# A change to a kernel

A Trainium2 kernel in raw Bass. Each change is traced through the code before it is run; then its result is given, and at the end why.

## The inputs

From the reference program:

~~~python
D_MODEL = 1024
BATCH = 1
SEQ = 512
DEPTH = 1
CHUNK = 64
N_LEFT_CHUNKS = 8
BAND = (N_LEFT_CHUNKS + 1) * CHUNK
D_MIX = D_MODEL
D_ATTN = D_MIX // 2
HEAD_DIM = 64
N_HEADS = D_ATTN // HEAD_DIM
D_POOL = D_MIX - D_ATTN
POOL_WINDOWS = (2, 4, 8, 16)
N_POOL_GROUPS = len(POOL_WINDOWS)
POOL_GROUP_DIM = D_POOL // N_POOL_GROUPS
REL_CLIP = 128
N_REL = 2 * REL_CLIP + 1
D_FF = 2816
D_IN = 3 * D_ATTN + D_POOL
EPS = 1e-6
NEG_INF = -1e30
N_DIFF_HEADS = 4
DIFF_HEAD_DIM = 64
DIFF_V_DIM = 2 * DIFF_HEAD_DIM
DIFF_WIDTH = N_DIFF_HEADS * DIFF_V_DIM
N_MLSTM_HEADS = 4
MLSTM_QK_DIM = 64
MLSTM_V_DIM = 128
MLSTM_WIDTH = N_MLSTM_HEADS * MLSTM_V_DIM
MIX_WIDTH = DIFF_WIDTH + MLSTM_WIDTH
CONV_WIDTH = 4
Q_BLOCK = 128
D_FF_2 = 4 * D_MODEL
ROPE_THETA = 10000.0
IN_WIDTH = sum(IN_SIZES)
IN_OFFSETS = tuple(int(o) for o in np.cumsum(IN_SIZES)[:-1])
CONV_CH = 2 * N_MLSTM_HEADS * MLSTM_QK_DIM
_drawn_inputs = setup_inputs
def setup_inputs(seed=0):
    out = dict(first_inputs(seed))
    for name, value in second_inputs(seed + 1).items():
        if name != "x":
            out[name + "_2"] = value
    return out
def setup_inputs(seed=0):
    import zlib
    import numpy as np
    out = dict(_drawn_inputs(seed))
    spreads = {}
    factors = {'q_norm': 4.405, 'k_norm': 4.821, 'conv_b_2': 8.0, 'b_igate_2': 8.0, 'lambda_k2_2': 6.17}
    for name, (base, spread) in spreads.items():
        noise = np.random.default_rng([zlib.crc32(name.encode()), seed]).standard_normal(out[name].shape)
        drawn = base * np.exp(spread * noise) if base else spread * noise
        out[name] = __import__('jax').numpy.asarray(drawn.astype(out[name].dtype))
    for name, factor in factors.items():
        out[name] = (out[name] * factor).astype(out[name].dtype)
    return out
~~~

## The kernel

This version passes the check below. Parts that the changes do not touch are left out, as marked.

~~~python
from contextlib import ExitStack
import numpy as np
import concourse.bass as bass
from concourse import mybir
ALU = mybir.AluOpType
ACT = mybir.ActivationFunctionType
F32 = mybir.dt.float32
F32R = mybir.dt.float32r
P = 128
S = 512
TT = S // P
D = 1024
DT = D // P
EPS = 1e-6
BIG = 1e30
N_REL, REL_ROW = 257, 384
# ... lines 17 to 20 left out
DH = 4
# ... lines 22 to 27 left out
RING = 4
# ... lines 29 to 81 left out
HID, NHID = numbered([("f1_up0", HALF), ("f1_up1", FT - HALF), ("f2_up0", HALF), ("f2_up1", FT - HALF),
                      ("f3_up0", HALF), ("f3_up1", HALF)])
GEN, _ = numbered([("f1", 8), ("m1", 8), ("f2", 8), ("m2", 8), ("f3", 32)])
X_NEW, _ = numbered([("input", 8), ("f2", 8), ("post", 4)])
X_ORDER = (0, 1, 6, 7, 3, 2, 4, 5)
X_TURNED, _ = numbered([("input", 8), ("m2", 8)])
TOKEN_SQ, _ = numbered([("input", 4), ("mix", 8), ("x", 4), ("out", 8)])
TOKEN_STD, _ = numbered([("mix", 4), ("out", 4)])
F3_ORDER = (0, 4, 1, 5, 2, 6, 3, 7)
SQ, _ = numbered([("m1", 8), ("f2", 8), ("m2", 16)])
SPREAD, _ = numbered([("f1", 1), ("m1", 1), ("f2", 1), ("m2", 1)])
NORM = {n: i for i, n in enumerate(["m1", "f2", "m2"])}
GAINS = ["ffn1_norm", "mix_norm", "ffn2_norm", "final_norm", "norm_mix_pre_2", "norm_mlp_pre_2"]
def build(nc, t):
    with ExitStack() as ctx:
        def sb(name, shape, dt=F32, stack=ctx):
            return stack.enter_context(nc.sbuf_tensor(name, shape, dt))
        def sem(name):
            return ctx.enter_context(nc.semaphore(name))
        with ExitStack() as s:
            x = sb("x", [P, DT, S], F32, s)
        x_low = sb("x_low", [P, DT, S], F32R)
        part = []
# ... lines 105 to 111 stand in the diff
            with ExitStack() as s:
                w_raw.append(sb(f"w_raw{r}", [P, 1024], F32, s))
            w_low.append(sb(f"w_low{r}", [P, 1024], F32R))
        w_high = [sb(f"w_high{r}", [P, 1024], F32R) for r in range(RING)]
        const = sb("const", [P, C_ALL])
        gains = sb("gains", [P, len(GAINS), DT])
        ones_r = sb("ones_r", [P, P], F32R)
        rstd = sb("rstd", [P, S])
        sq = sb("sq", [P, 2, S])
        sq_sum = sb("sq_sum", [P, 2, S])
        std_col = sb("std_col", [P, 2 * TT])
        r_col = sb("r_col", [P, 4 * TT])
        eps_col = sb("eps_col", [P, 1])
        head_std = sb("head_std", [P, TT * 2 * HEADS])
        head_rstd = sb("head_rstd", [P, TT * 2 * HEADS])
        mix_ss = sb("mix_ss", [P, 2, TT])
        mix_std = sb("mix_std", [P, TT])
        mix_r = sb("mix_r", [P, TT])
        pre_ss = sb("pre_ss", [P, TT])
        pre_q = sb("pre_q", [P, 2, TT])
        out_ss = sb("out_ss", [P, 2, TT])
        out_std = sb("out_std", [P, TT])
# ... lines 134 to 204 left out
        x_tok = over[2][:, 0:8, :].rearrange("p a b -> p (a b)").rearrange("p (t d) -> p t d", t=TT)
        qk_raw = over[2][:, 8:16, :]
        by_token = lambda a: a.rearrange("p a b -> p (a b)").rearrange("p (t d) -> p t d", t=TT)
        mixed = by_token(over[2][:, 0:8, :])
        x_turn = by_token(over[2][:, 8:16, :])
# ... lines 210 to 215 left out
        def turn_bank(t, n):
            return bank[(2, 4, 6, 4)[t] + n // 4][:, n % 4 * P:(n % 4 + 1) * P]
        def f3_half(t, c):
            return over[1][:, (12 if c else 4) + t, :]
        def f3_out(t, c):
            return over[1][:, (8 if c else 0) + t, :]
        def f3_in(k):
            return (part[1][:, k, :], part[1][:, 8 + k, :]) if k < 4 else (f3_rest[:, k - 4, :], f3_rest[:, k, :])
        def out2_bank(c, t):
            return bank[(6, 7, 1, 0)[t] if c else t]
        def f3_bank(c, t):
            return bank[(RES["f3_dn0"] + t) % BANKS if c else 4 + t]
        o_diff = over[1][:, 4:8, :]
        mqk_raw = x[:, 0:4, :]
        gate_o = x[:, 0:4, :]
        mv_raw = x[:, 4:8, :]
        plain = over[2][:, 8:13, :].rearrange("p a b -> p (a b)").rearrange("p (b n) -> p b n", n=P)
        def pool_bank(j):
            return bank[3 + j]
        def plain_unit(c, q):
            first, step = (15 - 5 * q, 6) if c else (q + 1, 5)
            return plain[:, first:first + step * q + 1:step, :]
# ... lines 238 to 243 stand in the diff
        def num_bank(h, j):
            return (6, 7, 1)[(2 * h + j // 2) % 3]
        bank = [ctx.enter_context(nc.psum_tensor(f"bank{i}", [P, S], F32)) for i in range(8)]
        landed = [sem(f"landed{r}") for r in range(RING)]
        x_in = [sem(f"x_in{c}") for c in range(4)]
        ident_in, const_in = sem("ident_in"), sem("const_in")
        small_in, rel_in = sem("small_in"), sem("rel_in")
        bias_in = [sem(f"bias_in{n}") for n in range(4)]
        rel_padded, rel_stored, rel_repeated, bias_cleared = sem("rel_padded"), sem("rel_stored"), sem("rel_repeated"), sem("bias_cleared")
        consts_made, small_made = sem("consts_made"), sem("small_made")
        w_hi, w_lo, w_used = sem("w_hi"), sem("w_lo"), sem("w_used")
        acc_ready, acc_free = sem("acc_ready"), sem("acc_free")
        x_new, xt_hi, xt_lo = sem("x_new"), sem("xt_hi"), sem("xt_lo")
        sq_ready, sq_added = sem("sq_ready"), sem("sq_added")
        stat_ready, std_ready, rcol_ready, recip_ready = sem("stat_ready"), sem("std_ready"), sem("rcol_ready"), sem("recip_ready")
        bc_ready, rstd_ready = sem("bc_ready"), sem("rstd_ready")
        z_ready, s_ready, t_ready, hid_hi, hid_done = sem("z_ready"), sem("s_ready"), sem("t_ready"), sem("hid_hi"), sem("hid_done")
        ev_hi = sem("ev_hi")
        v1 = sem("dve_step")
        pool_step = sem("pool_step")
        gate_in, gain_in, lam_made, lam_summed = sem("gate_in"), sem("gain_in"), sem("lam_products_ready"), sem("lam_summed")
        pads_zero = sem("pads_zero")
# ... lines 266 to 348 left out
        out_stored, x_spilled, y_final = sem("out_stored"), sem("x_spilled"), sem("out_part_ready")
# ... lines 350 to 355 left out
            "qk_full_ready"))
        h_turned, h_rows_hi, h_rows_lo = sem("head_rstd_turned"), sem("head_rows_hi"), sem("head_rows_lo")
        e_rturned, e_rows_hi, e_rows_lo = sem("d_rstd_turned"), sem("d_rows_hi"), sem("d_rows_lo")
        select_made, select4_made = sem("head_select_made"), sem("select4_made")
        a_score, a_biased, a_exp, a_turned, a_thi, a_tlo, a_weighed, a_ohi, a_olo = (sem(n) for n in (
            "scores_ready", "scores_biased", "exp_ready", "probs_turned", "turned_hi",
            "turned_lo", "values_weighed", "head_out_hi", "head_out_lo"))
        a_recip, a_spread, a_spread_out, a_normed = sem("sums_inverted"), sem("inverses_spread"), sem("inverses_copied"), sem("head_out_normed")
        far_copied = sem("far_copied")
        pool_done, pd_hi, pd_lo = sem("pooled"), sem("pooled_hi"), sem("pooled_lo")
        x_scaled = sem("x_scaled")
        g_abs, g_exp, g_ln, g_rows, g_turn, g_cols = (sem(n) for n in (
            "gate_abs", "gate_exp", "gate_ln", "gate_rows_ready", "gate_turned", "gate_cols_ready"))
        rope_in_sem = sem("rope_tables_in")
        rows_filled = sem("rows_filled")
        tables_scaled = sem("rope_tables_scaled")
        r_perm, r_cos = [sem("rope_swapped0"), sem("rope_swapped1")], sem("rope_cos_ready")
        r_full = sem("rope_ready")
        e_score, e_biased, e_exp, e_prob, e_turned, e_kept, e_out, e_sq, e_copied, e_stat, e_var, e_std, e_rec, e_bc, e_full, e_hi, e_lo = (
            sem("d_" + n) for n in ("scores_ready", "scores_masked", "exp_ready", "probs_ready", "probs_turned",
                                    "turned_kept", "out_ready", "sq_ready", "out_copied", "stat_added",
                                    "variance_ready", "std_ready", "rstd_ready", "bc_ready", "normed", "normed_hi", "normed_lo"))
# ... lines 378 to 383 stand in the diff
                                    "normed", "normed_hi", "normed_lo"))
        block = ctx.enter_context(nc.Block())
        @block.sync
        def _(sp):
            sp.dma_start(const[:, 0:P], t["const"][:, 0:P]).then_inc(ident_in, 16)
            for c in range(4):
                cols = slice(2 * P * c, 2 * P * (c + 1))
                sp.dma_start(x_tok[:, :, cols], t["x"][0].rearrange("(t p) d -> p t d", p=P)[:, :, cols]).then_inc(x_in[c], 16)
                if c == 0:
                    fetch(sp, 0, w_dram["ffn1_w_gate"][:, :, 0:P])
            fetch(sp, 1, w_dram["ffn1_w_up"][:, :, 0:P])
            sp_up(sp, "f1_up0", ("ffn1_w_gate", "ffn1_w_up"), 0, HALF)
            sp_down(sp, "f1_dn0", "ffn1_w_down", 0, HALF)
            sp_up(sp, "f1_up1", ("ffn1_w_gate", "ffn1_w_up"), HALF, FT - HALF)
            sp_down(sp, "f1_dn1", "ffn1_w_down", HALF, FT - HALF)
            sp_cols(sp, "qk", "w_in", 8, 0)
            sp_rows(sp, "v", "w_in", S * 2)
            for j in range(4):
                fetch(sp, BLK["u"] + j, w_dram["w_in"][:, :, 3 * S + (3 - j) * P:3 * S + (4 - j) * P])
            fetch(sp, BLK["poolw"], t["pool_w"][0].rearrange("g c d -> c g d"))
            sp_cols(sp, "out1", "w_out", 8, 0)
            sp.wait_ge(qk_full_ready, 8)
# ... lines 406 to 416 left out
            def swap_halves(i):
                sp.wait_ge(acc_free, RES["dqk"] + i + 1)
                if i >= 2:
                    sp.wait_ge(r_full, i - 1)
# ... lines 421 to 432 left out
            def row(name):
                src = t[name][0].copy()
                return bass.AP(src.tensor, src.offset, [[0, P], [1, D]])
            sp.wait_ge(r_full, 8)
# ... lines 437 to 439 left out
            sp.wait_ge(e_biased, 8 * DH)
# ... lines 441 to 456 left out
        def _(act):
            def load(dst, src):
                SMALL.append(1)
# ... lines 460 to 478 left out
            def load_smalls(n):
# ... lines 480 to 484 left out
                if n == 1:
                    act.wait_ge(rel_stored, 16)
                    one = rel_pad_dram[0:1, 0:1].copy()
                    act.dma_start(rel_rep_dram, bass.AP(one.tensor, one.offset, [[0, P], [1, HEADS * REL_ROW]])).then_inc(rel_repeated, 16)
            def split_hi(b, it=None, step=0):
# ... lines 490 to 500 left out
                for piece in block_parts(b, it):
                    last = act.copy(piece(w_high[b % RING]), piece(w_raw[b % RING]))
                last.then_inc(w_hi, 1)
# ... lines 504 to 518 left out
            def norm_copy(name, dst, extra=0):
                act.wait_ge(bc_ready, SPREAD[name] + 1 + extra)
                act.copy(dst[:], bank[5][:]).then_inc(rstd_ready, 1)
            def up(name, dst, gated, head=None):
                per = 2 if gated else 4
                tiles = FT - HALF if (gated and name.endswith("1")) else HALF
                def turn(it):
                    for j in range(per):
# ... lines 527 to 547 left out
                        act.copy(dst[:, bass.ds(idx, 1), :] if it is not None else dst[:, idx, :],
# ... lines 549 to 583 left out
            def ffn(f, hid):
# ... lines 585 to 587 left out
                def each(n):
                    if f == 1 and n == 0:
                        act.wait_ge(small_in, 16 * len(SMALL))
                        act.wait_ge(const_in, 16)
                        act.copy(ones_r[:], CI(C_ONES)).then_inc(ev_hi, 1)
# ... lines 593 to 603 left out
            def bias_load(h):
                if h >= 4:
                    act.wait_ge(a_biased, 2 * TT * (h // 2 - 1))
                for row0, width in ((0, 192), (64, 256)):
                    at = REL_ROW * h + P - 1 - row0
                    first = rel_rep_dram[row0:row0 + 1, at:at + 1].copy()
# ... lines 610 to 617 left out
            for i in range(8):
# ... lines 619 to 621 left out
                if i == 3:
                    act.copy(head_select[:], const[:, C_HROW:C_HROW + 2 * S]).then_inc(select_made, 1)
# ... lines 624 to 633 left out
            act.copy(head_rows[0:2 * HEADS, :], bank[5][0:2 * HEADS, :]).then_inc(h_rows_hi, 1)
# ... lines 635 to 643 left out
            def a_turned_even(w):
# ... lines 645 to 648 left out
                act.copy(plain_unit(0, q), bank[6][:, 0:(q + 1) * P].rearrange("p (k n) -> p k n", n=P)).then_inc(a_thi, 1)
            def d_keep_turned(w):
# ... lines 651 to 654 left out
                act.copy(plain_unit(h % 2, q),
                         bank[6 + w % 2][:, 0:(q + 1) * P].rearrange("p (k n) -> p k n", n=P)).then_inc(e_kept, 1)
            def pooled_hi(j):
                act.wait_ge(pool_done, j + 1)
                act.copy(part[1][:, 4 + j, :], u_pad[:, 3 - j, PAD:]).then_inc(pd_hi, 1)
            def a_spread_copy(p):
# ... lines 661 to 663 left out
                act.copy(a_bc[:, p % 2, :], bank[2][:]).then_inc(a_spread_out, 1)
            def a_pair_hi(p):
                act.wait_ge(a_normed, p + 1)
                act.copy(part[1][:, p, :], a_full[:, p % 2, :]).then_inc(a_ohi, 1)
# ... lines 668 to 703 left out
            def x_copy(g):
                t_, half = divmod(g, 2)
                act.wait_ge(x_turned, X_TURNED["m2"] + g + 1)
                act.activation(x_turn[:, t_, half * S:(half + 1) * S], bank[4 + half][:], ACT.Identity,
                               scale=r_col[:, t_:t_ + 1]).then_inc(x_kept, 1)
                if half:
                    act.wait_ge(x_kept, g + 1)
                    act.dma_start(x_spill[:, t_, :], x_turn[:, t_, :]).then_inc(x_spilled, 16)
            act.wait_ge(x_new, X_NEW["f2"] + DT)
            split_hi(BLK["gate"] + AHEAD)
            split_hi(BLK["dqk"] + AHEAD)
            act.copy(select4[:], const[:, C_SEL4:C_SEL4 + TT * P]).then_inc(select4_made, 1)
            norm_std("m2")
            act.wait_ge(rcol_ready, 1)
            act.activation(std_col[:, TT:2 * TT], r_col[:, 3 * TT:4 * TT], ACT.Sqrt, scale=1.0 / D, bias=eps_col[:]).then_inc(std_ready, 1)
            norm_copy("m2", rstd)
            act.wait_ge(acc_free, RES["gate"] + 1)
            act.activation(scan[:, 2, :], scan[:, 1, :], ACT.Abs, bias=gate_b[0:MH, 1:2]).then_inc(g_abs, 1)
            act.wait_ge(g_abs, 1)
            act.activation(scan[:, 2, 0:S], scan[:, 2, 0:S], ACT.Exp, scale=-1.0).then_inc(g_exp, 1)
            act.wait_ge(g_exp, 1)
            act.activation(scan[:, 2, 0:S], scan[:, 2, 0:S], ACT.Ln, bias=1.0).then_inc(g_ln, 1)
            def rope_in(i):
                act.wait_ge(acc_ready, RES["dqk"] + i + 1)
                if i >= 4:
# ... lines 729 to 747 stand in the diff
                               scale=r_col[:, TT + i:TT + i + 1]).then_inc(acc_free, 1)
            def d_expo(u):
                n = (u // 2 % TT + 1) * P
                act.wait_ge(e_biased, u + 1)
                if u >= 6:
                    act.wait_ge(e_turned, u // 2 - 2)
                act.activation(d_p[:, u % 6, 0:n], d_s[:, u % 2, 0:n], ACT.Exp, scale=-1.0,
                               bias=d_min[:, u:u + 1], accum_out=d_sum[:, u:u + 1]).then_inc(e_exp, 1)
            def d_square(h):
                act.wait_ge(e_out, h + 1)
                if h >= 2:
                    act.wait_ge(e_stat, h - 1)
                act.activation(sq[:, h % 2, :], bank[h % 2][:], ACT.Square).then_inc(e_sq, 1)
                act.copy(o_diff[:, h, :], bank[h % 2][:]).then_inc(e_copied, 1)
            def value_raw(k):
                act.wait_ge(acc_ready, RES["mv"] + k + 1)
                act.activation(mv_raw[:, k, :], bank[3][:], ACT.Identity, scale=r_col[:, TT + k:TT + k + 1]).then_inc(acc_free, 1)
            def m_expo(u):
                h, k = divmod(u, TT)
                act.wait_ge(m_diag, h + 1)
                if u >= 3:
                    act.wait_ge(m_prod, u - 2)
                last = act.activation(m_e[:, u % 3, 0:P], m_dm[:, h % 2, k, :], ACT.Exp, bias=a_col[:, k, h:h + 1])
                if k < TT - 1:
                    last = act.activation(m_e[:, u % 3, P:S - k * P], bank[0][:, (k + 1) * P:], ACT.Exp, bias=a_col[:, k, h:h + 1])
                last.then_inc(m_exp, 1)
            def conv_hi(i):
                act.wait_ge(c_act, i + 1)
                act.wait_ge(e_score, 8 * (i + 1))
                act.activation(part[1][:, 8 + i, :], c_acc[:, i, :], ACT.Copy, scale=0.0625 if i < 2 else 0.5).then_inc(c_hi, 1)
            def value_copy(k):
                if k == 0:
                    act.wait_ge(e_out, DH)
                act.wait_ge(acc_free, RES["mv"] + k + 1)
                act.copy(mv_plain[:, k, :, 0:P], mv_raw[:, k, :].rearrange("p (h c) -> p h c", h=MH)).then_inc(mv_ready, 1)
            act.wait_ge(x_spilled, 16 * TT)
            for w in range(4 * DH + 8):
# ... lines 785 to 788 left out
                if w < 4 * DH:
# ... lines 790 to 793 left out
                if 2 <= w < 4 * DH + 2:
# ... lines 795 to 823 left out
            def d_normed_hi(h):
                act.wait_ge(e_full, h + 1)
                act.copy(part[1][:, 4 + h, :], d_full[:, h % 2, :]).then_inc(e_hi, 1)
            for u in range(MH * TT + 5):
# ... lines 828 to 831 left out
                if u == 1:
                    act.wait_ge(e_var, 1)
                    act.activation(head_std[:, 0:TT * DH], head_std[:, 0:TT * DH], ACT.Sqrt).then_inc(e_std, 1)
                if u == 4:
                    act.wait_ge(e_rturned, 1)
                    act.copy(rstd_rows[0:DH, :], bank[2][0:DH, :]).then_inc(e_rows_hi, 1)
# ... lines 838 to 924 left out
        def _(dve):
# ... lines 926 to 930 left out
            def split_lo(b, it=None, step=0):
# ... lines 932 to 937 left out
                for piece in block_parts(b, it):
                    last = dve.tensor_tensor(piece(w_low[b % RING]), piece(w_raw[b % RING]), piece(w_high[b % RING]).bitcast(F32),
                                             ALU.subtract)
                last.then_inc(w_lo, 1)
# ... lines 942 to 944 left out
            def residual_lo(gen, n, g, dst):
                dve.wait_ge(xt_hi, GEN[gen] + n + 1)
                dve.scalar_tensor_tensor(dst[:, 8 + n, :], x[:, n, :], gains[:, g, n:n + 1], dst[:, n, :].bitcast(F32),
                                         ALU.mult, ALU.subtract).then_inc(xt_lo, 1)
# ... lines 949 to 956 left out
            def up(name, dst, gated, head=None):
                per = 2 if gated else 4
                tiles = FT - HALF if (gated and name.endswith("1")) else HALF
                def turn(it):
                    for j in range(per):
# ... lines 962 to 988 left out
                        dve.tensor_tensor(low_of(dst, place, idx, it), ff_t[:, j % 2, :], place.bitcast(F32), ALU.subtract).then_inc(hid_done, 1)
# ... lines 990 to 1012 left out
            for n in range(DT):
                dve.wait_ge(xt_hi, GEN["f1"] + n + 1)
                dve.scalar_tensor_tensor(part[0][:, 8 + n, :], x_bank(n)[:], gains[:, 0, n:n + 1], part[0][:, n, :].bitcast(F32),
                                         ALU.mult, ALU.subtract).then_inc(xt_lo, 1)
# ... lines 1017 to 1024 left out
            def pad_rows():
# ... lines 1026 to 1030 left out
                last = rel_rows[:, N_REL - 1:N_REL].copy()
                backwards = bass.AP(last.tensor, last.offset, [list(last.ap[0]), [-1, N_REL]])
                dve.tensor_scalar(rel_back[:, REL_ROW - N_REL:], backwards, far[:], -1.0, ALU.subtract, ALU.mult).then_inc(rel_padded, 1)
# ... lines 1034 to 1037 left out
            def small_products():
                dve.wait_ge(small_in, 16 * len(SMALL))
                for i in range(2):
                    last = dve.tensor_tensor(lam_pr[0:64, i:i + 1], lam_in[0:64, 2 * i:2 * i + 1],
                                             lam_in[0:64, 2 * i + 1:2 * i + 2], ALU.mult)
                last.then_inc(lam_made, 1)
# ... lines 1044 to 1046 left out
            def lam_finish():
                dve.wait_ge(ev_hi, 3)
                link(dve.tensor_tensor(neg_lam[:], lam_ex[:, 1:2], lam_ex[:, 0:1], ALU.subtract))
# ... lines 1050 to 1085 left out
            dve.tensor_tensor(head_rows[32:32 + 2 * HEADS, :], bank[5][0:2 * HEADS, :], head_rows[0:2 * HEADS, :].bitcast(F32),
                              ALU.subtract).then_inc(h_rows_lo, 1)
            for i in range(8):
# ... lines 1089 to 1091 left out
                dve.scalar_tensor_tensor(over[1][:, i, :], qk_raw[:, i, :], qk_gain[:, i // 4:i // 4 + 1],
                                         bank[6 + i % 2][:], ALU.mult, ALU.mult).then_inc(qk_full_ready, 1)
            for i in range(TT):
                acc = result(RES["v"] + i)
                dve.tensor_scalar(over[2][:, i, :], acc[:], r_col[:, i:i + 1], None, ALU.mult).then_inc(acc_free, 1)
# ... lines 1097 to 1123 left out
            def a_pair_lo(p):
                dve.wait_ge(a_ohi, p + 1)
                dve.tensor_tensor(part[1][:, 8 + p, :], a_full[:, p % 2, :], part[1][:, p, :].bitcast(F32), ALU.subtract).then_inc(a_olo, 1)
            def pooled_lo(j):
                dve.wait_ge(pd_hi, j + 1)
                dve.tensor_tensor(part[1][:, 12 + j, :], u_pad[:, 3 - j, PAD:], part[1][:, 4 + j, :].bitcast(F32),
                                  ALU.subtract).then_inc(pd_lo, 1)
# ... lines 1131 to 1154 left out
            def pool_out_lo(j):
# ... lines 1156 to 1158 left out
                dve.scalar_tensor_tensor(part[1][:, 12 + j, :], pool_bank(j)[:], pool_gain[:, g:g + 1], part[1][:, 4 + j, :].bitcast(F32),
                                         ALU.mult, ALU.subtract).then_inc(acc_free, 1)
# ... lines 1161 to 1199 left out
            def gate_rows(part_):
                if part_ == 0:
                    dve.wait_ge(g_ln, 1)
                    dve.wait_ge(rows_filled, 1)
                    link(dve.tensor_tensor(logf, logf, scan[:, 2, :], ALU.subtract))
                    link(dve.tensor_tensor_scan(f_sum, logf, const[0:MH, C_SEL4:C_SEL4 + S], 0.0, ALU.add, ALU.min))
                if part_ == 1:
                    link(dve.scalar_tensor_tensor(a_row, i_raw, gate_b[0:MH, 0:1], f_sum, ALU.add, ALU.subtract))
                    link(dve.tensor_tensor_scan(m_row, a_row, a_row, 0.0, ALU.max, ALU.max))
                if part_ == 2:
                    link(dve.tensor_scalar(max_rows[0:MH, :], m_row, -1.0, None, ALU.mult))
                    link(dve.scalar_tensor_tensor(max_rows[32:32 + MH, :], m_row, -1.0, max_rows[0:MH, :].bitcast(F32), ALU.mult, ALU.subtract))
                if part_ == 3:
                    dve.tensor_tensor(f_sum, f_sum, m_row, ALU.add).then_inc(g_rows, 1)
            dve.wait_ge(rope_in_sem, 16)
            tables = const[:, C_COS:C_COS + 2 * S].rearrange("p (a n) -> p a n", a=2)
            dve.tensor_tensor(tables, tables, rstd[:].rearrange("p (a n) -> p a n", a=1).broadcast_to([P, 2, S]),
                              ALU.mult).then_inc(tables_scaled, 1)
            dve.wait_ge(tables_scaled, 1)
            def rope_sum(i):
                dve.wait_ge(r_perm[i % 2], 64 * (i // 2 + 1))
                link(dve.tensor_tensor(rope_w[:, i % 2, :], rope_w[:, i % 2, :], const[:, C_SIN:C_SIN + S], ALU.mult))
                dve.wait_ge(r_cos, i + 1)
                dve.tensor_tensor(over[1][:, i, :], rope_c[:, i % 2, :], rope_w[:, i % 2, :], ALU.add).then_inc(r_full, 1)
            for i in range(8):
                if i > 0:
                    split_lo(BLK["dqk"] + i + AHEAD)
                if i >= 2:
# ... lines 1228 to 1240 stand in the diff
                n = (u // 2 % TT + 1) * P
                dve.wait_ge(e_score, u + 1)
                if u >= 2:
                    dve.wait_ge(e_exp, u - 1)
                dve.tensor_tensor_reduce(out=d_s[:, u % 2, 0:n], in0=bank[4 + u % 2][:, 0:n],
                                         in1=d_mask[:, S - n:S], scale=1.0, scalar=3e38, op0=ALU.add,
                                         op1=ALU.min, accum_out=d_min[:, u:u + 1]).then_inc(e_biased, 1)
            def d_combine(w):
                n = (w % TT + 1) * P
                p0, p1 = d_p[:, 2 * w % 6, 0:n], d_p[:, 2 * w % 6 + 1, 0:n]
                dve.wait_ge(e_exp, 2 * w + 2)
                link(dve.reciprocal(d_rec[:, w:w + 1], d_sum[:, 2 * w + 1:2 * w + 2]))
                link(dve.scalar_tensor_tensor(d_lam[:, w % 16:w % 16 + 1], d_sum[:, 2 * w:2 * w + 1], neg_lam[:], d_rec[:, w:w + 1],
                                              ALU.mult, ALU.mult))
                dve.scalar_tensor_tensor(p0, p1, d_lam[:, w % 16:w % 16 + 1], p0, ALU.mult, ALU.add).then_inc(e_prob, 1)
            def convolve(i):
                o, y = c_acc[:, i, :], mqk_raw[:, i, :]
                link(dve.tensor_scalar(o, y, conv_w[:, CONV - 1, i:i + 1], conv_b[:, i:i + 1], ALU.mult, ALU.add))
                for back in range(1, CONV):
                    ins = dve.scalar_tensor_tensor(o[:, back:], y[:, 0:S - back], conv_w[:, CONV - 1 - back, i:i + 1], o[:, back:], ALU.mult, ALU.add)
                    if back < CONV - 1:
                        link(ins)
# ... lines 1263 to 1283 left out
            def conv_lo(i):
                dve.wait_ge(c_hi, i + 1)
                dve.scalar_tensor_tensor(part[1][:, i, :], c_acc[:, i, :], 0.0625 if i < 2 else 0.5,
                                         part[1][:, 8 + i, :].bitcast(F32), ALU.mult, ALU.subtract).then_inc(c_lo, 1)
            dve.wait_ge(x_turned, X_TURNED["m2"] + 2 * TT)
            for w in range(4 * DH + 8):
                if w < 4 * DH:
# ... lines 1291 to 1294 left out
                if 1 <= w <= 4 * DH:
# ... lines 1296 to 1314 left out
            dve.wait_ge(e_out, DH)
# ... lines 1316 to 1322 left out
            def d_normed_lo(h):
                dve.wait_ge(e_hi, h + 1)
                dve.tensor_tensor(part[1][:, 12 + h, :], d_full[:, h % 2, :], part[1][:, 4 + h, :].bitcast(F32),
                                  ALU.subtract).then_inc(e_lo, 1)
            for u in range(MH * TT + 4):
# ... lines 1328 to 1335 left out
                if u == 1:
                    dve.wait_ge(e_stat, DH)
                    first = d_sum[:].rearrange("p (h q c) -> p q h c", h=DH, c=2)[:, :, :, 0]
                    by_token = lambda a: a[:, 0:TT * DH].rearrange("p (q h) -> p q h", h=DH)
                    link(dve.scalar_tensor_tensor(by_token(head_rstd), first, EPS, first, ALU.mult, ALU.mult))
                    dve.scalar_tensor_tensor(head_std[:, 0:TT * DH], bank[2][:, 0:TT * DH], 1.0 / P, head_rstd[:, 0:TT * DH],
                                             ALU.mult, ALU.add).then_inc(e_var, 1)
                if u == 2:
                    dve.wait_ge(e_std, 1)
                    dve.reciprocal(head_rstd[:, 0:TT * DH], head_std[:, 0:TT * DH]).then_inc(e_rec, 1)
                if u == 5:
                    dve.wait_ge(e_rows_hi, 1)
                    dve.tensor_tensor(rstd_rows[32:32 + MH, :], bank[2][0:MH, :], rstd_rows[0:MH, :].bitcast(F32), ALU.subtract).then_inc(e_rows_lo, 1)
# ... lines 1349 to 1381 left out
            def m_gated_lo(h):
                dve.wait_ge(m_hi, h + 1)
                dve.scalar_tensor_tensor(part[0][:, 8 + h, :], m_full[:, h % 2, :], mlstm_gain[:, h:h + 1],
                                         part[0][:, h, :].bitcast(F32), ALU.mult, ALU.subtract).then_inc(m_lo, 1)
# ... lines 1386 to 1407 left out
            def mix_lo(t_):
                for i, n in enumerate(F3_ORDER):
                    dve.wait_ge(xt_hi, GEN["f3"] + DT * t_ + i + 1)
                    dve.scalar_tensor_tensor(f3_in(n)[1][:, t_ * P:(t_ + 1) * P], turn_bank(t_, n),
                                             gains[:, 5, n:n + 1], f3_in(n)[0][:, t_ * P:(t_ + 1) * P].bitcast(F32),
                                             ALU.mult, ALU.subtract).then_inc(xt_lo, 1)
# ... lines 1414 to 1474 left out
        def _(pool):
# ... lines 1476 to 1492 left out
            sum_squares("m1")
            for j in range(4):
                g = 3 - j
                pool.wait_ge(acc_free, RES["u"] + j + 1)
                pool.wait_ge(pads_zero, 1)
                src = u_pad[:, g, :]
                for k in range(g + 1):
                    dst = win[:, k % 2, :]
                    link(pool.tensor_tensor(dst[:, PAD:], src[:, PAD:], src[:, PAD - 2 ** k:PAD - 2 ** k + S], ALU.add))
                    src = dst
                link(pool.tensor_tensor(src[:, PAD:2 * PAD], src[:, PAD:2 * PAD], const[:, C_POOL + 16 * g:C_POOL + 16 * (g + 1)], ALU.mult))
                link(pool.tensor_scalar(src[:, PAD:], src[:, PAD:], 0.5 ** (g + 1), None, ALU.mult))
                pool.tensor_tensor(u_pad[:, g, PAD:], src[:, PAD:], u_pad[:, g, PAD:], ALU.subtract).then_inc(pool_done, 1)
                pool.wait_ge(pool_done, j + 1)
            sum_squares("f2")
            pool.wait_ge(stat_ready, NORM["m2"])
            for n in range(DT):
                for which in range(2):
                    add_square(SQ["m2"] + 2 * n + which, which, n == 0)
            pool.wait_ge(tables_scaled, 1)
            for i in range(8):
                pool.wait_ge(acc_free, RES["dqk"] + i + 1)
# ... lines 1515 to 1520 stand in the diff
                return part[region][:, k, :], part[region][:, 8 + k, :]
            def finish(mm):
                mm.then_inc(acc_ready, 1)
            def norm_stat(name, sums=1):
                pe.wait_ge(sq_added, SQ[name] + DT * sums)
                for s_ in range(sums):
                    for i in range(TT):
                        mm = pe.matmul(bank[4][:, s_ * TT + i:s_ * TT + i + 1], sq_sum[:, s_, i * P:(i + 1) * P],
                                       const[:, C_ONES:C_ONES + 1], start=True, stop=True)
                mm.then_inc(stat_ready, 1)
            def norm_spread(name):
                n = SPREAD[name]
                col = TT if name == "m2" else 0
                pe.wait_ge(recip_ready, n + 1)
                if n > 0:
                    pe.wait_ge(rstd_ready, n)
                else:
                    pe.wait_ge(x_new, X_NEW["input"] + X_ORDER.index(3) + 1)
                for i in range(TT):
                    mm = pe.matmul(bank[5][:, i * P:(i + 1) * P], r_col[:, col + i:col + i + 1].broadcast_to([P, P]), CI(C_IDENT),
                                   start=True, stop=True)
                mm.then_inc(bc_ready, 1)
# ... lines 1543 to 1613 left out
            def values(name, region, after=None):
                for j in range(4):
# ... lines 1616 to 1618 left out
                    for kk in range(2):
                        k = 2 * j + kk
                        x_hi, x_lo = parts(region, k)
# ... lines 1622 to 1650 left out
            def ffn(f, region, hid):
                src = lambda k: parts(region, k)
# ... lines 1653 to 1692 left out
            def side_steps(name, first, last, src, out=3):
                for step in range(first, last):
# ... lines 1695 to 1705 left out
            def a_scores(w):
                p, q = divmod(w, TT)
                n = (q + 1) * P
                for c in range(2):
# ... lines 1710 to 1713 left out
                    rows_ = slice(64 * c, 64 * c + 64)
                    pe.matmul(bank[4 + c][:, 0:n], over[1][rows_, p, q * P:(q + 1) * P], over[1][rows_, 4 + p, 0:n],
                              start=True, stop=True).then_inc(a_score, 1)
            def a_weigh(p, k):
# ... lines 1718 to 1722 left out
                for c in range(2):
                    pe.matmul(bank[p % 2][64 * c:64 * (c + 1), k * P:], over[2][:, k, P * p + 64 * c:P * p + 64 * (c + 1)],
                              plain_keys(c, k), start=k == 0, stop=k == TT - 1).then_inc(a_weighed, 1)
            def a_weigh_cols(p, q0, q1):
# ... lines 1727 to 1730 left out
                for k in range(q1):
                    for c in range(2):
                        mm = pe.matmul(bank[p % 2][64 * c:64 * (c + 1), max(k, q0) * P:q1 * P],
                                       over[2][:, k, P * p + 64 * c:P * p + 64 * (c + 1)], plain_keys(c, k, max(k, q0), q1),
# ... lines 1735 to 1779 left out
            def d_weigh(h, k):
# ... lines 1781 to 1784 left out
                mm = pe.matmul(bank[h % 2][:, k * P:], over[2][:, k, P * h:P * (h + 1)], plain_keys(h % 2, k), start=k == 0, stop=k == TT - 1)
# ... lines 1786 to 1829 left out
                    pe.wait_ge(x_new, X_NEW["f2"] + DT)
                    pe.wait_ge(rstd_ready, SPREAD["m2"] + 1)
                if g >= 2:
                    pe.wait_ge(x_kept, g - 1)
                for j in range(4):
                    mm = pe.transpose(bank[4 + half][:, j * P:(j + 1) * P], x[:, 4 * half + j, t_ * P:(t_ + 1) * P], CI(C_IDENT))
                mm.then_inc(x_turned, 1)
            def after_dqk(i):
                if i >= 2:
                    turn_x(i - 2)
            columns("dqk", 8, x_in2, after_dqk, need=lambda k: norm_spread("m2") if k == 6 else None)
            def after_dv(j):
                if j < 2:
                    turn_x(6 + j)
                if j == 2:
                    pe.wait_ge(g_rows, 1)
                    pe.wait_ge(x_kept, 2 * TT)
                    for row, place in ((2, 0), (1, TT)):
                        for i in range(TT):
                            mm = pe.transpose(bank[5][:, (place + i) * MH:(place + i + 1) * MH], scan[:, row, i * P:(i + 1) * P],
                                              const[0:MH, C_IDENT:C_IDENT + MH])
                    mm.then_inc(g_turn, 1)
            values("dv", 0, after_dv)
# ... lines 1853 to 1863 stand in the diff
                                   start=True, stop=True)
                return mm
            def spread4(dst, h, rows):
                return pe.matmul(dst[:], select4[:, P * h:P * (h + 1)], rows[:], start=True, stop=True)
            def d_stat(h):
                pe.wait_ge(e_sq, h + 1)
                head_sums(bank[2], h, sq[:, h % 2, :]).then_inc(e_stat, 1)
            def m_spread_max(h):
                if h == 0:
                    pe.wait_ge(e_copied, 3)
                else:
                    pe.wait_ge(m_exp, TT * h)
                spread4(bank[0], h, max_rows).then_inc(m_bc, 1)
            def m_scores(u):
                h, k = divmod(u, TT)
                rows_ = slice(64 * (h % 2), 64 * (h % 2) + 64)
                qt, kt = h // 2, 2 + h // 2
                if u == 0:
                    pe.wait_ge(e_biased, 8 * DH)
                    pe.wait_ge(c_lo, 3)
                if u == 2 * TT:
                    pe.wait_ge(c_lo, 4)
                if u >= 2:
                    pe.wait_ge(m_prod, u - 1)
                split3(pe, bank[4 + u % 2][:, 0:S - k * P], part[1][rows_, 8 + kt, k * P:(k + 1) * P], part[1][rows_, kt, k * P:(k + 1) * P],
                       part[1][rows_, 8 + qt, k * P:], part[1][rows_, qt, k * P:], True, True).then_inc(m_score, 1)
            def m_values(u):
# ... lines 1891 to 1894 left out
                if j % 2 == 0:
                    half = 2 * h + j // 2
                    if half == 2:
                        pe.wait_ge(e_copied, DH)
                    if half >= 3:
                        pe.wait_ge(m_ncp, half - 2)
                out = bank[num_bank(h, j)][:, j % 2 * MV:(j % 2 + 1) * MV]
                for k in range(j + 1):
                    cols = slice((j - k) * P, (j - k + 1) * P)
                    mm = pe.matmul(out, weight_of(TT * h + k)[:, cols], mv_plain[:, k, h, :], start=(k == 0), stop=(k == j))
                mm.then_inc(m_pv, 1)
            def side_values(name, first, last, region):
                for step in range(first, last):
                    i, k = divmod(step, DT)
                    j, kk = divmod(k, 2)
                    if k == 0:
                        pe.wait_ge(acc_free, RES[name] + i)
                    if i == 0 and kk == 0:
                        block_ready(pe, BLK[name] + j)
                    hi, lo = w_tiles(BLK[name] + j, S)
                    x_hi, x_lo = parts(region, k)
                    mm = split3(pe, bank[3][:], x_hi[:, i * P:(i + 1) * P], x_lo[:, i * P:(i + 1) * P], hi[:, kk, :], lo[:, kk, :],
                                k == 0, k == DT - 1, (i == 0 and k == 0) or (i == TT - 1 and kk == 0 and j > 0))
                    if k == DT - 1:
                        finish(mm)
            fill = [4 * w for w in range(10)] + [38, 40, 44, 48, 52, 56, 58, 60, 62, 64, 64, 64, 64, 64, 64]
            def d_fill(w):
# ... lines 1922 to 1928 stand in the diff
                    d_scores(2 * w)
                    d_scores(2 * w + 1)
                    if w == 0:
                        pe.wait_ge(acc_free, RES["dv"] + TT)
                    if w % 2 == 1:
                        d_fill(w)
                if 7 <= w < 4 * DH + 7:
                    d_weigh(*divmod(w - 7, TT))
                if 2 <= w < 4 * DH + 2:
                    d_turn(w - 2)
                if w % 2 == 0 or w >= 4 * DH:
                    d_fill(w)
                if w >= 12 and (w - 12) % TT == 0:
                    d_stat((w - 12) // TT)
                if w == 20:
                    m_spread_max(0)
            for u in range(MH * TT + 2):
                if u < MH * TT:
                    if u % TT == TT - 1 and u // TT + 1 < MH:
                        m_spread_max(u // TT + 1)
                    m_scores(u)
                    if u == 1:
                        d_stat(DH - 1)
                    if u == 4:
                        turn_rstd(bank[2], DH, e_rec, e_rturned)
# ... lines 1954 to 1979 left out
            def out2_step(c, t_, k, new):
                hi, lo = w_tiles(BLK["out2"] + 4 * c + k // 2, S)
                m_hi, m_lo_ = mix2(k)
                cols = slice(t_ * P, (t_ + 1) * P)
# ... lines 1984 to 2006 left out
            pe.wait_ge(e_full, DH)
# ... lines 2008 to 2038 left out
            def up_half(q, half, x_ready):
                hi, lo = w_tiles(BLK["f3_up0"] + q)
                out = bank[(RES["f3_up0"] + q) % BANKS]
                cols = slice(2 * P * half, 2 * P * (half + 1))
# ... lines 2043 to 2058 left out
            def token_step(name, c, t_, k, new):
                hi, lo = w_tiles(BLK[name] + 8 * c + k // 2, S)
                cols = slice(t_ * P, (t_ + 1) * P)
# ... lines 2062 to 2065 left out
            def token_down(name, c, hid, last):
                for k in range(last):
# ... lines 2068 to 2110 left out
~~~

## The check

Each version is built for the chip and then run in the instruction-level simulator with its race detector on. The run must end, and the outputs must be finite and agree with the reference within bounds. A version can fail by a data race, a semaphore race, a deadlock, NaN or inf, wrong values, a read of memory that it has not written, or a refusal by the build. The simulator fills memory that was never written with NaN and refuses most reads of bytes that still belong to an earlier tile.

## Change 1, to the kernel above

~~~diff
--- before.py
+++ after.py
@@ -105,7 +105,7 @@
         over = []
         for r in range(3):
             with ExitStack() as s:
-                over.append(sb(f"region{r}_f32", [P, 16, S], F32, s))
+                over.append(sb(f"region{r}_f32", [P, 16 if r < 2 else 18, S], F32, s))
             part.append(sb(f"region{r}", [P, 16 if r < 2 else 18, S], F32R))
         w_raw, w_low = [], []
         for r in range(RING):
@@ -238,6 +238,19 @@
         def plain_keys(c, k, q0=None, q1=TT):
             first = (5 * (3 - k) if c else 6 * k + 1) - k
             return plain[:, first + (k if q0 is None else q0):first + q1, :].rearrange("p b n -> p (b n)")
+        def d_place(table, h, c):
+            region, slot = table[h][c]
+            return (x_low if region == 0 else part[region])[:, slot, :]
+        D_QUERY = (((1, 8), (1, 9)), ((1, 12), (1, 13)), ((2, 4), (2, 17)), ((1, 14), (1, 15)))
+        D_KEY = (((1, 10), (1, 11)), ((0, 4), (0, 5)), ((1, 4), (1, 5)), ((1, 2), (1, 3)))
+        D_KEY_LOW = (((2, 5), (2, 6)), ((2, 7), (2, 16)), ((2, 13), (2, 14)), ((2, 15), (1, 6)))
+        def d_query(h, c):
+            return d_place(D_QUERY, h, c)
+        def d_key(h, c):
+            return d_place(D_KEY, h, c)
+        def d_key_low(h, c):
+            return d_place(D_KEY_LOW, h, c)
+        HOME, OTHER = (slice(0, 64), slice(64, 128)), (slice(64, 128), slice(0, 64))
         mv_plain = over[2][:].rearrange("p a b -> p (a b)")[:, 0:TT * MH * MV].rearrange("p (k h c) -> p k h c", k=TT, h=MH)
         def weight_of(u):
             return over[2][:, 8 + u % WSLOTS, 0:S - u % TT * P]
@@ -378,6 +391,8 @@
         c_sum, c_tanh, c_act, c_hi, c_lo, mo_tanh = (sem(n) for n in (
             "conv_ready", "conv_tanh", "conv_silu", "conv_hi", "conv_lo", "gate_o_tanh"))
         mv_ready = sem("mv_ready")
+        e_query_hi, e_query_lo, e_key_hi, e_key_lo, e_padded = (sem("d_" + n) for n in (
+            "query_hi", "query_lo", "key_hi", "key_lo", "key_pads_zero"))
         m_bc, m_score, m_diag, m_exp, m_prod, m_pv, m_floor, m_nsq, m_ncp, m_var, m_std, m_scaled, m_turned, m_norm, m_hi, m_lo = (
             sem("m_" + n) for n in ("rows_spread", "scores_ready", "diag_ready", "exp_ready", "weights_ready", "values_added", "floor_ready", "num_sq_ready",
                                     "num_copied", "variance_ready", "std_ready", "num_scaled", "num_turned",
@@ -729,19 +744,38 @@
                     act.wait_ge(r_full, i - 3)
                 act.activation(rope_y[:, i % 4, :], bank[(RES["dqk"] + i) % BANKS][:], ACT.Copy,
                                scale=-0.125 if i < 4 else 1.0).then_inc(acc_free, 1)
+            def d_query_hi(h):
+                act.wait_ge(r_full, h + 1)
+                for c in range(2):
+                    last = act.copy(d_query(h, c)[HOME[c], :], over[1][HOME[c], h, :])
+                last.then_inc(e_query_hi, 1)
+            def d_key_hi(h):
+                act.wait_ge(r_full, 5 + h)
+                if h == 2:
+                    act.wait_ge(e_key_lo, 2)
+                if h == 3:
+                    act.wait_ge(e_query_lo, DH)
+                for c in range(2):
+                    act.copy(d_key(h, c)[HOME[c], :], over[1][HOME[c], 4 + h, :])
+                    last = act.copy(d_key(h, c)[OTHER[c], :], over[1][HOME[c], 4 + h, :])
+                last.then_inc(e_key_hi, 1)
             for i in range(8):
                 if i > 0:
                     split_hi(BLK["dqk"] + i + AHEAD)
                 rope_in(i)
                 if i >= 3:
                     x_copy(i - 3)
+                if i >= 4:
+                    d_query_hi(i - 4)
             for i in range(6, 8):
                 x_copy(i - 1)
                 if i == 7:
                     x_copy(7)
                 split_hi(BLK["dv"] + i - 6 + AHEAD)
+                d_key_hi(i - 6)
             for i in range(2, 4):
                 split_hi(BLK["dv"] + i + AHEAD)
+                d_key_hi(i)
             for i in range(TT):
                 act.wait_ge(acc_ready, RES["dv"] + i + 1)
                 act.activation(over[2][:, i, :], bank[(RES["dv"] + i) % BANKS][:], ACT.Identity,
@@ -1228,13 +1262,35 @@
                     rope_sum(i - 2)
                 if i >= 2:
                     gate_rows(i - 2)
+            def d_query_lo(h):
+                dve.wait_ge(e_query_hi, h + 1)
+                for c in range(2):
+                    last = dve.tensor_tensor(d_query(h, c)[OTHER[c], :], over[1][HOME[c], h, :],
+                                             d_query(h, c)[HOME[c], :].bitcast(F32), ALU.subtract)
+                last.then_inc(e_query_lo, 1)
+            def d_key_lo(h):
+                dve.wait_ge(e_key_hi, h + 1)
+                if h == 2:
+                    dve.wait_ge(x_spilled, 16 * TT)
+                if h == 3:
+                    dve.wait_ge(e_key_lo, 3)
+                for c in range(2):
+                    last = dve.tensor_tensor(d_key_low(h, c)[HOME[c], :], over[1][HOME[c], 4 + h, :],
+                                             d_key(h, c)[HOME[c], :].bitcast(F32), ALU.subtract)
+                last.then_inc(e_key_lo, 1)
             for i in range(6, 8):
                 rope_sum(i)
+                d_query_lo(2 * (i - 6))
+                d_query_lo(2 * (i - 6) + 1)
                 split_lo(BLK["dv"] + i - 6 + AHEAD)
+            d_key_lo(0)
+            d_key_lo(1)
             split_lo(BLK["dv"] + 2 + AHEAD)
             dve.wait_ge(g_turn, 1)
             dve.tensor_copy(gate_col[:].rearrange("p r t h -> p (r t h)"), bank[5][:, 0:2 * TT * MH]).then_inc(g_cols, 1)
+            d_key_lo(2)
             split_lo(BLK["dv"] + 3 + AHEAD)
+            d_key_lo(3)
             link(dve.memset(d_mask[:, 0:S - P], 0.0))
             link(dve.tensor_copy(d_mask[:, S - P:], CI(C_CAUSAL)))
             def d_min_of(u):
@@ -1515,6 +1571,16 @@
                 if i >= 2:
                     pool.wait_ge(r_full, i - 1)
                 pool.tensor_tensor(rope_c[:, i % 2, :], rope_y[:, i % 4, :], const[:, C_COS:C_COS + S], ALU.mult).then_inc(r_cos, 1)
+            pool.wait_ge(r_cos, 8)
+            for h in range(DH):
+                if h == 2:
+                    pool.wait_ge(x_spilled, 16 * TT)
+                if h == 3:
+                    pool.wait_ge(e_key_lo, 3)
+                for c in range(2):
+                    if h or c:
+                        pool.wait_ge(e_padded, 2 * h + c)
+                    pool.memset(d_key_low(h, c)[OTHER[c], :].bitcast(F32), 0.0).then_inc(e_padded, 1)
         @block.tensor
         def _(pe):
             def parts(region, k):
@@ -1853,11 +1919,16 @@
             def d_scores(u):
                 w, c = divmod(u, 2)
                 h, q = divmod(w, TT)
-                n, rows_ = (q + 1) * P, slice(64 * c, 64 * c + 64)
+                n = (q + 1) * P
+                if q == 0 and c == 0:
+                    pe.wait_ge(e_query_lo, h + 1)
+                    pe.wait_ge(e_key_lo, h + 1)
+                    pe.wait_ge(e_padded, 2 * h + 2)
                 if u >= 2:
                     pe.wait_ge(e_biased, u - 1)
-                pe.matmul(bank[4 + u % 2][:, 0:n], over[1][rows_, h, q * P:(q + 1) * P], over[1][rows_, 4 + h, 0:n],
-                          start=True, stop=True).then_inc(e_score, 1)
+                out, queries = bank[4 + u % 2][:, 0:n], d_query(h, c)[:, q * P:(q + 1) * P]
+                pe.matmul(out, queries, d_key(h, c)[:, 0:n], start=True, stop=False)
+                pe.matmul(out, queries, d_key_low(h, c)[:, 0:n], start=False, stop=True).then_inc(e_score, 1)
             def head_sums(dst, h, squares):
                 for t_ in range(TT):
                     mm = pe.matmul(dst[:, MH * t_ + h:MH * t_ + h + 1], squares[:, t_ * P:(t_ + 1) * P], const[:, C_ONES:C_ONES + 1],
@@ -1922,7 +1993,6 @@
                 a, b = fill[w], fill[w + 1]
                 side_steps("mqk", min(a, 32), min(b, 32), x_in2)
                 side_values("mv", max(a, 32) - 32, max(b, 32) - 32, 0)
-            pe.wait_ge(r_full, 8)
             pe.wait_ge(g_cols, 1)
             for w in range(4 * DH + 8):
                 if w < 4 * DH:
~~~

### Trace

1. The diff, hunk by hunk.
- `over[2]` grows from 16 to 18 slots, the size `part[2]` already has.
- New tables `D_QUERY`, `D_KEY`, `D_KEY_LOW` place padded tiles in `x_low`, `part[1]`, `part[2]`. `HOME`/`OTHER` are partition halves.
- Five semaphores are added: `e_query_hi/lo`, `e_key_hi/lo`, `e_padded`.
- ACT gains `d_query_hi` (i = 4..7) and `d_key_hi` (four calls).
- DVE gains `d_query_lo` and `d_key_lo`.
- Pool gains eight memsets after `r_cos` 8.
- PE: `d_scores` becomes two full-height F32R matmuls into bank 4 or 5, with waits at each head's first unit.
- PE: `pe.wait_ge(r_full, 8)` is removed.

2. Space. `over` is opened on an inner stack `s` that closes before `part` is allocated, so the two share bytes. Eighteen slots of F32 occupy exactly `part[2]`, and nothing grows. `x` and `x_low` alias in the same way.

3. Arithmetic. Take h=0, c=1. HOME is 64:128, where the query holds q_hi; OTHER, 0:64, holds q_lo. The key has k_hi in both halves, so the first matmul gives q_hi·k_hi + q_lo·k_hi. The low key has k_lo in HOME and zero in OTHER, so the second adds q_hi·k_lo. Only q_lo·k_lo is missing, as in a three-term split. Flags are `start=True, stop=False` then `start=False, stop=True`, and `e_score` rises on the second, so one count per unit remains.

4. Operand legality. The DVE subtracts read two SBUF inputs on the same HOME partitions, so the quadrant hazard that the Trainium skill gives on its VectorE page does not arise. Outputs shift by 64 partitions; printed code already shifts from 0 to 32 (`head_rows[32:...]` from `bank[5][0:...]`). ACT and DVE write as F32R. Pool writes zeros through a `bitcast(F32)` view in SBUF and touches no PSUM.

5. Who writes each byte before PE reads it? Query HOME is ACT, query OTHER is DVE (`e_query_lo` h+1, which follows `e_query_hi`). Key halves are ACT and key-low HOME is DVE (`e_key_lo` h+1 follows `e_key_hi`). Key-low OTHER is Pool (`e_padded` 2h+2). All 128 partitions of all three tiles are covered. The removed `r_full` 8 is implied at head 3 by `e_key_lo` 4, and earlier heads need only their own rope outputs.

6. Overwritten rope sources. Rope outputs are `over[1]` 0..7.
- Key 2 goes to slots 4,5, the raw keys of heads 0,1: `if h == 2: act.wait_ge(e_key_lo, 2)` follows both readers.
- Key 3 goes to slots 2,3, raw queries 2,3: `act.wait_ge(e_query_lo, DH)`.
- Low key 3, c=1, goes to slot 6, raw key 2: DVE and Pool both wait for `e_key_lo` 3, and they write opposite halves.

7. Is `x_low` 4,5 still being read as `x`? `d_key_hi(1)` comes after `x_copy(7)`, which waits for the eighth m2 turn, so the PE transposes have finished. These bytes are also `mv_raw` 0,1. `value_raw(0)` needs mv block 0. `fill` gives steps 32..39 at w=8, 9 and 10 (32→36→38→40), while head 1 is scored at w=4..7 earlier in the PE queue. MATMULs complete in program order, so this closes.

8. Slots 13..15 of region 2 belong to `x_turn`. DVE and Pool wait `x_spilled` 64 at h=2 and keep it for h=3. Slot 4 (query 2) and slots 5, 6, 7, 16, 17 lie outside both `x_turn` (8..15) and `plain` (8..12). The dv outputs use 0..3. `mv_plain` may run into slot 4, but `value_copy(0)` waits `e_out` DH.

9. Deadlock. ACT `d_key_hi(2)` wants `e_key_lo` 2. DVE reaches `d_key_lo(1)` after `split_lo(dv+1+AHEAD)`, whose ACT half precedes `d_key_hi(1)`. DVE then waits `g_turn`, which needs `x_kept` 8 and early dv blocks; ACT issued `x_copy(7)` before. `split_hi(dv+3+AHEAD)` waits only behind `e_key_lo` 2, already met. DVE's `d_query_lo(3)` at i=7 needs ACT i=7, whose `rope_in(7)` needs `r_full` 4 from earlier rope sums. Pool waits on `x_spilled` and `e_key_lo` 3, and nothing before the scores waits on Pool. No cycle appears.

10. Semaphore counts. `e_padded` rises once per memset and Pool waits 2h+c before each next one, so 2h+2 is met only by both halves of head h. The other four each have one incrementing engine.

11. Does `o_diff` hit key 2? `act.copy(o_diff[:, h, :], ...)` with h=0 writes `over[1]` slot 4, which is now `D_KEY[2][0]`, read by units 16, 18, 20, 22. `d_square(0)` waits `e_out` 1. PE's `d_weigh(0, 3)` is at w=10, before `d_scores(22)` at w=11. So `e_out` alone does not order the copy after unit 22.

12. What else could order it: `d_expo(22)` waits `e_biased` 23, which follows unit 22's matmul. If ACT calls `d_square(0)` after `d_expo(22)`, the access is safe. PE asks for `e_sq` 1 only at w=12 (`d_stat`), after `d_scores(24, 25)`, so a call at ACT's w=11 tail or at w=12 would suit. The call itself is left out. Slot 5 needs `e_out` 2 (w=14) and slot 6 needs `e_out` 3 (w=18), both after the relevant scores.

13. Does the convolution hit the new tiles? `conv_hi(i)` writes slots 8..11 after `e_score` 8(i+1): queries of head 0 and keys of head 0, dead at 8. `conv_lo(2)` writes slot 2, now `D_KEY[3][0]`, read until unit 30, yet its chain gives only `e_score` 24. `conv_lo(3)` has 32 and is safe.

14. `conv_lo(2)` is safe if DVE reaches it after the bias step of unit 30, which waits `e_score` 31 at w=15. Its call is also left out. `m_scores(0)` asks for `c_lo` 3 beside `e_biased` 32, and the fourth only at u = 2·TT, which fits late calls. Slots 12..15 of region 1 next take `d_normed_lo` after `e_full`, well past the scores; whether a left-out view such as `c_acc` or `rope_y` lies there is not printed.

15. Weighing. Arithmetic, coverage, counts, deadlock and the guarded overwrites all close on printed lines. Two accesses depend on unseen call positions: the copy into slot 4 and `conv_lo(2)` into slot 2, either giving a data race if called early. The riskiest new access is the head 2 key in slot 4, which `e_biased` through `d_expo` closes if the copy comes after `d_expo(22)`. The PE-side timing of `d_stat` and `c_lo` favours late calls. The forecast is a pass, with a data race as the main alternative.

Verdict before the run: it passes the check (chance of passing: 60 in 100).

### Result

The version passed the check. It also gave the right result on a Trainium2 chip.

## Why change 1 passed

A near version failed with a data race:

~~~text
RaceCondition: Single-core race (core 0)
WRITE(region1) without proper synchronization with prior op READ(region1_f32) which is DVE instruction #637, but this WRITE is only synchronized with DVE instructions through #633.
Prior Instruction I-3679 : DVE TensorTensor out=[dt.float32r@region2_set+596992:[[9216, 64], [1, 512]]] in=[dt.float32@region1_f32_set+527360:[[8192, 64], [1, 512]], dt.float32@region1_set+526848:[[8192, 64], [1, 512]]] op=AluOpType.subtract  update:S[d_key_lo]++1
[cut]
~~~

From that version to this one:

~~~diff
--- before.py
+++ after.py
@@ -1273,4 +1273,6 @@
                 if h == 2:
                     dve.wait_ge(x_spilled, 16 * TT)
+                if h == 3:
+                    dve.wait_ge(e_key_lo, 3)
                 for c in range(2):
                     last = dve.tensor_tensor(d_key_low(h, c)[HOME[c], :], over[1][HOME[c], 4 + h, :],
~~~

Head 3's second low key is stored at `(1, 6)` in `D_KEY_LOW`. That is slot 6 of region 1, where the raw key of head 2 lies. `d_key_lo(2)` reads that raw key and `d_key_lo(3)` overwrites it, both on DVE.

The near version lacks only `if h == 3: dve.wait_ge(e_key_lo, 3)` in `d_key_lo`. Its message names the reader, I-3679, an `ALU.subtract` updating `d_key_lo`. The two inputs start 512 elements apart, one slot: raw slot 6 and key slot 5, so this is `d_key_lo(2)` with c = 1 on partitions 64 to 127. The writer is not named. The one added wait stands in `d_key_lo(3)`, whose c = 1 subtract writes the same partitions of slot 6. Pool's memset writes `OTHER[1]`, the other half, and keeps its own wait.

DVE queue order did not satisfy the checker: the write was synchronized through #633, the read is #637. With the line, the third `e_key_lo` increment, attached to that very read, must arrive first. The rule comes from the message. The Trainium skill's VectorE page measures same-engine read-after-write, not this write-after-read; whether the near version would harm a chip is not run.

The trace in hindsight. The forecast was right. Step 6 decided it: it names slot 6, raw key 2, and the `e_key_lo` 3 wait on both DVE and Pool, the line the near version lacks.

Step 9 is false in "nothing before the scores waits on Pool": `rope_sum` has `dve.wait_ge(r_cos, i + 1)`, which Pool increments, and `d_scores` waits on `e_padded`, also Pool's. No cycle follows, since Pool's `r_full` wait there is i - 1.

Steps 11 to 14 rested on left-out call positions for `d_square` and `conv_lo`. The pass settles those doubts for the simulator: neither write into slot 4 nor slot 2 raced. Step 15 ranked slot 4 as riskiest; the near run shows a break at slot 6.

To carry over. When a change packs new tiles into slots whose old contents the same loop still reads, match each destination slot to the raw slot of earlier heads, and find a wait or an explicit drain that covers the last reader even when reader and writer share VectorE.
